# A change to a kernel

A Trainium2 kernel in Tile. Each change is traced through the code before it is run; then its result is given, and at the end why.

## The inputs

From the reference program:

~~~python
D_MODEL = 1024
BATCH = 1
SEQ = 2048
DEPTH = 1
N_MIXERS = 4
D_FF = 4 * D_MODEL
RMS_EPS = 1e-6
CONV_KERNEL = 31
SHORT_CONV = 3
FOX_HEADS = 16
FOX_HEAD_DIM = D_MODEL // FOX_HEADS
Q_BLOCK = 128
GLA_HEADS = 4
GLA_DK = D_MODEL // 2
GLA_DV = D_MODEL
GLA_DK_HEAD = GLA_DK // GLA_HEADS
GLA_DV_HEAD = GLA_DV // GLA_HEADS
GLA_GATE_RANK = 16
GLA_TAU = 16.0
GLA_CHUNK = 64
kernel_name = "interleaved_conv_fox_gla_hybrid"
_drawn_inputs = setup_inputs
def setup_inputs(seed: int = 0) -> dict:
    key = jax.random.key(seed)
    ks = iter(jax.random.split(key, 40))
    f32 = jnp.float32
    def nrm(shape, scale):
        return jax.random.normal(next(ks), shape, f32) * scale
    def gain(shape):
        return 1.0 + nrm(shape, 0.05)
    nA, nB, nC, nD = (_layers_of(m) for m in range(N_MIXERS))
    D = D_MODEL
    return {
        "x": nrm((BATCH, SEQ, D), 1.0),
        "mix_norm": gain((DEPTH, D)),
        "mlp_norm": gain((DEPTH, D)),
        "mlp_w1": nrm((DEPTH, D, D_FF), D ** -0.5),
        "mlp_w2": nrm((DEPTH, D_FF, D), D_FF ** -0.5),
        "a_w_in": nrm((nA, D, 2 * D), D ** -0.5),
        "a_b_in": nrm((nA, 2 * D), 0.02),
        "a_conv_w": nrm((nA, CONV_KERNEL, D), CONV_KERNEL ** -0.5),
        "a_conv_b": nrm((nA, D), 0.02),
        "a_ln_g": gain((nA, D)),
        "a_ln_b": nrm((nA, D), 0.02),
        "a_w_out": nrm((nA, D, D), D ** -0.5),
        "a_b_out": nrm((nA, D), 0.02),
        "b_w_in": nrm((nB, D, 3 * D), D ** -0.5),
        "b_conv_w": nrm((nB, SHORT_CONV, D), SHORT_CONV ** -0.5),
        "b_w_out": nrm((nB, D, D), D ** -0.5),
        "c_w_qkv": nrm((nC, D, 3 * D), D ** -0.5),
        "c_q_norm": gain((nC, FOX_HEAD_DIM)),
        "c_k_norm": gain((nC, FOX_HEAD_DIM)),
        "c_w_f": nrm((nC, D, FOX_HEADS), 0.1 * D ** -0.5),
        "c_b_f": 2.0 + nrm((nC, FOX_HEADS), 1.0),
        "c_w_out": nrm((nC, D, D), D ** -0.5),
        "d_w_in": nrm((nD, D, 2 * GLA_DK + 2 * GLA_DV), D ** -0.5),
        "d_w_g1": nrm((nD, D, GLA_GATE_RANK), D ** -0.5),
        "d_w_g2": nrm((nD, GLA_GATE_RANK, GLA_DK), GLA_GATE_RANK ** -0.5),
        "d_b_g": nrm((nD, GLA_DK), 0.02),
        "d_o_norm": gain((nD, GLA_DV_HEAD)),
        "d_w_out": nrm((nD, GLA_DV, D), GLA_DV ** -0.5),
    }
def setup_inputs(seed=0):
    import zlib
    import numpy as np
    out = dict(_drawn_inputs(seed))
    spreads = {}
    factors = {'a_b_in': 4.834, 'a_conv_b': 2.802, 'a_ln_b': 5.095, 'a_b_out': 3.09}
    for name, (base, spread) in spreads.items():
        noise = np.random.default_rng([zlib.crc32(name.encode()), seed]).standard_normal(out[name].shape)
        drawn = base * np.exp(spread * noise) if base else spread * noise
        out[name] = __import__('jax').numpy.asarray(drawn.astype(out[name].dtype))
    for name, factor in factors.items():
        out[name] = (out[name] * factor).astype(out[name].dtype)
    return out
~~~

## The kernel

This version passes the check below. Parts that the changes do not touch are left out, as marked.

~~~python
from contextlib import ExitStack
import numpy as np
import concourse.bass as bass
import concourse.tile as tile
from concourse import mybir
from concourse._compat import with_exitstack
from concourse.masks import make_identity
F32 = mybir.dt.float32
F32R = mybir.dt.float32r
AF = mybir.ActivationFunctionType
ALU = mybir.AluOpType
PSUM = bass.MemoryType.PSUM
P = 128
D = 1024
S = 2048
F = 4096
TAPS = 31
HALO = TAPS - 1
EPS = 1e-6
T = 512
NB = S // T
KD = D // P
NF = F // P
G = 4
# ... lines 25 to 31 stand in the diff
NV = 64
@with_exitstack
def conformer_mlp(ctx: ExitStack, tc, xT, w_in, w_out, w1, w2, vecs, conv_w, outT):
    nc = tc.nc
    pool = lambda name, **k: ctx.enter_context(tc.tile_pool(name=name, **k))
    const = pool("const", bufs=1)
    dram = pool("dram", bufs=1, space=bass.MemoryType.DRAM)
    psl = pool("psl", bufs=1, space=PSUM)
    front = ctx.enter_context(ExitStack())
    acts = sb = front.enter_context(tc.tile_pool(name="sb", bufs=1))
    n_act, n_tmp = 2 * KD, 4
    psp = front.enter_context(tc.tile_pool(name="psp", bufs=5, space=PSUM))
    psc = front.enter_context(tc.tile_pool(name="psc", bufs=2, space=PSUM))
    vec = const.tile([P, NV], F32, name="vec")
    nc.sync.dma_start(vec, vecs)
    cw = const.tile([P, KD, TAPS], F32, name="cw")
    nc.sync.dma_start(cw, conv_w)
    ident = const.tile([P, P], F32, name="ident")
    make_identity(nc, ident)
    nc.vector.tensor_scalar_mul(ident, ident, float(D))
    inv = const.tile([P, P], F32, name="inv")
    nc.vector.memset(inv, 1.0 / D)
    inv_r = const.tile([P, P], F32R, name="inv_r")
    nc.scalar.copy(inv_r, inv)
    mhalf = const.tile([P, NB], F32, name="mhalf")
    nc.gpsimd.memset(mhalf, -0.5)
    def v(col):
        return vec[:, col : col + 1]
    def halves(hl, src, eng):
        nc.scalar.copy(hl[:, 0, :], src)
        eng.tensor_sub(hl[:, 1, :], src, hl[:, 0, :].bitcast(F32))
    def act_tile():
        return acts.tile([P, 2, T], F32R, name="act", tag="act", bufs=n_act)
    def hid_tile():
        return sb.tile([P, 2, T], F32R, name="hid", tag="hid", bufs=2 * G)
    def act_split(src, eng=nc.vector):
        hl = act_tile()
        halves(hl, src, eng)
        return hl
    def hid_split(src, eng=nc.vector):
        hl = hid_tile()
        halves(hl, src, eng)
        return hl
    def raw_w():
        return sb.tile([P, KD * P], F32, name="raw", tag="raw", bufs=2)
    def w_tile():
# ... lines 78 to 84 stand in the diff
            return hl[:, a, at : at + P]
        return w
    def load_w(src, eng=nc.vector):
        raw, hl = raw_w(), w_tile()
        nc.sync.dma_start(raw, src)
        halves(hl, raw, eng)
        return lambda k, a: hl[:, a, k * P : (k + 1) * P]
    tasks = []
    def poll():
        for t in list(tasks):
            t[1] -= 1
            while t[1] <= 0:
                n = next(t[0], None)
                if n is None:
                    tasks.remove(t)
                    break
                t[1] = n
    def spawn(gen):
        tasks.append([gen, 1])
        return tasks[-1]
    def finish(t):
        for _ in t[0]:
            pass
        if t in tasks:
            tasks.remove(t)
    def mm(ps, w, xs):
        for k, x in enumerate(xs):
            for i, (a, b) in enumerate(((0, 0), (0, 1), (1, 0))):
                nc.tensor.matmul(
                    ps,
                    lhsT=w(k, a),
                    rhs=x[:, b, :],
                    start=k == 0 and i == 0,
                    stop=k == len(xs) - 1 and i == 2,
                )
            poll()
    def bank():
        return psp.tile([P, T], F32, name="ps", tag="ps")
    def halo_tile():
        return sb.tile([P, HT], F32, name="h", tag="h", bufs=2 * KD)
    def tmp(name, ln=False):
        return sb.tile([P, T], F32, name=name, tag="lt" if ln else "t", bufs=3 if ln else n_tmp)
    def stream(name, src, n=T, tag="st"):
        t = sb.tile([P, HT], F32, name=name, tag=tag, bufs=3)
        nc.sync.dma_start(t[:, :n], src)
        return t[:, :n]
    def x_tile(k, b):
        return stream("xt", xT[k * P : (k + 1) * P, b * T : (b + 1) * T])
    def stat_buf(ln, name, dtype):
        tag, bufs = ("lstat", 3) if ln else ("stat", 4)
        return sb.tile([P, T], dtype, name=name, tag=tag, bufs=bufs)
    class Stats:
        def __init__(self, ln, eng=nc.gpsimd):
            self.ln, self.eng, self.acc = ln, eng, None
        def bank(self):
            return psl.tile([P, T], F32, name="lps", tag="lps")
        def buf(self, name, dtype=F32):
            return stat_buf(self.ln, name, dtype)
        def add(self, k, t, eng=None):
            eng = eng or self.eng
            if k == 0:
                self.acc = t
            elif k == 1:
                out = self.buf("acc")
                eng.tensor_add(out, self.acc, t)
                self.acc = out
            else:
                eng.tensor_add(self.acc, self.acc, t)
        def add_square(self, k, t, eng=None):
            q = tmp("sq", self.ln)
            nc.scalar.activation(q, t, AF.Square)
            self.add(k, q, eng)
        def mean(self):
            with tc.high_priority():
                pm = self.bank()
                nc.tensor.matmul(pm, lhsT=inv, rhs=self.acc, start=True, stop=True)
                out = self.buf("mean")
                nc.scalar.copy(out, pm)
            return out
        def token_rstd(self):
# ... lines 165 to 173 left out
            with tc.high_priority():
                var = sb.tile([P, T // P], F32, name="var", tag="var", bufs=2)
                nc.vector.tensor_scalar_add(var, pv[:, : T // P], EPS)
                r = sb.tile([P, T // P], F32, name="r", tag="r", bufs=2)
                nc.gpsimd.tensor_tensor(r, var, mhalf, op=ALU.pow)
                rr = sb.tile([P, 2, T // P], F32R, name="rr", tag="rr", bufs=2)
# ... lines 180 to 182 left out
                for i in range(2):
                    dg.append(self.buf("dg", F32R))
                    for t in range(T // P):
                        half = rr[:, i, t : t + 1].bitcast(F32)
                        nc.vector.tensor_scalar_mul(dg[i][:, t * P : (t + 1) * P], ident, half)
            return dg
        def spread(self, dg):
# ... lines 190 to 192 left out
            with tc.high_priority():
                out = self.buf("rstd")
                nc.scalar.copy(out, pr)
# ... lines 196 to 199 left out
        def rstd_later(self, wait, gap):
            yield wait
            dg = self.token_rstd()
            yield gap
# ... lines 204 to 208 left out
    def scaled(k, x):
        hl = act_tile()
        nc.scalar.mul(hl[:, 0, :], x, v(V_MIX + k))
        nc.vector.scalar_tensor_tensor(
            hl[:, 1, :], x, v(V_MIX + k), hl[:, 0, :].bitcast(F32), ALU.mult, ALU.subtract
        )
        return hl
    def normed(k, x, rs, sp):
        xn = tmp("xn")
        nc.vector.scalar_tensor_tensor(xn, x, v(V_MIX + k), rs, ALU.mult, ALU.mult)
        return sp(xn)
    tails = [const.tile([P, HALO], F32, name=f"tail{j}") for j in range(KD)]
    spill = [[dram.tile([P, HALO + T], F32, name=f"spill{j}_{i}") for i in range(2)] for j in range(KD)]
    conv_out = [[dram.tile([P, T], F32, name=f"conv{j}_{i}") for i in range(2)] for j in range(KD)]
    def glu_weights(j, eng=nc.gpsimd):
        return [load_w(w_in[c], eng) for c in (j, KD + j)]
    def glu_weights_early(j, eng):
        out = []
        for c in (j, KD + j):
            raw = raw_w()
            nc.sync.dma_start(raw, w_in[c])
            hl = [hid_split(raw[:, h * T : (h + 1) * T], eng) for h in range(2)]
            out.append(lambda k, a, hl=hl: hl[k // 4][:, a, k % 4 * P : (k % 4 + 1) * P])
        return out
    def glu_mm(w, xs):
        pa, pg = bank(), bank()
        mm(pa, w[0], xs)
        mm(pg, w[1], xs)
        return pa, pg
    def glu(j, b, pa, pg, rs=None):
        sg = tmp("sg")
        if rs is None:
            nc.scalar.activation(sg, pg, AF.Sigmoid, bias=v(V_BIN + KD + j))
        else:
            nc.vector.tensor_mul(sg, pg, rs)
            nc.scalar.activation(sg, sg, AF.Sigmoid, bias=v(V_BIN + KD + j))
            ar = tmp("ar")
            nc.vector.tensor_mul(ar, pa, rs)
            pa = ar
        keep = b < 2
        h = halo_tile() if keep else sb.tile([P, HT], F32, name="hs", tag="st", bufs=3)
        nc.vector.scalar_tensor_tensor(h[:, HALO : HALO + T], pa, v(V_BIN + j), sg, ALU.add, ALU.mult)
        if b == 0:
            nc.gpsimd.memset(h[:, :HALO], 0.0)
        else:
            nc.scalar.copy(h[:, :HALO], tails[j])
        if b < NB - 1:
            nc.scalar.copy(tails[j], h[:, T : T + HALO])
# ... lines 257 to 259 left out
    def conv(j, h):
        acc = psc.tile([P, T], F32, name="cacc", tag="cacc")
        nc.vector.tensor_scalar(acc, h[:, 0:T], cw[:, j, 0:1], v(V_CB + j), ALU.mult, ALU.add)
        for k in range(1, TAPS):
            out = acc if k < TAPS - 1 else h[:, HALO : HALO + T]
            nc.vector.scalar_tensor_tensor(out, h[:, k : k + T], cw[:, j, k : k + 1], acc, ALU.mult, ALU.add)
        return h[:, HALO : HALO + T]
    def normalised(j, xc, rs):
        y = tmp("y", True)
        nc.vector.tensor_mul(y, xc, rs)
# ... lines 270 to 272 left out
    def conv_kept(hs):
        st = Stats(True)
        for j in range(KD):
            st.add(j, conv(j, hs[j]))
        return st
    def ln_kept(hs, st):
        mu = st.mean()
        for j in range(KD):
            xc = hs[j][:, HALO : HALO + T]
            nc.vector.tensor_sub(xc, xc, mu)
            st.add_square(j, xc, nc.vector)
        rs = st.rstd()
        return [act_split(normalised(j, hs[j][:, HALO : HALO + T], rs)) for j in range(KD)]
    def ln_spilled(i):
        st = Stats(True)
        for j in range(KD):
            c = conv(j, stream("hc", spill[j][i], HT, "hc"))
            st.add(j, c)
            nc.sync.dma_start(conv_out[j][i], c)
        mu = st.mean()
        for j in range(KD):
            c = stream("c", conv_out[j][i], tag="hc")
            nc.vector.tensor_sub(c, c, mu)
            st.add_square(j, c, nc.vector)
            nc.sync.dma_start(conv_out[j][i], c)
        rs = st.rstd()
        for j in range(KD):
            s = normalised(j, stream("xc", conv_out[j][i], tag="hc"), rs)
            nc.sync.dma_start(conv_out[j][i], s)
    def project(b, ss, eng=nc.vector):
        x2, xs = [], []
        st = Stats(False)
        for m in range(KD):
            w = load_w(w_out[m], eng)
            ps = bank()
            mm(ps, w, ss)
            o = halo_tile()[:, :T]
            nc.vector.scalar_tensor_tensor(o, ps, v(V_BO + m), x_tile(m, b), ALU.add, ALU.add)
            x2.append(o)
            st.add_square(m, o)
        def norm():
            rs = yield from st.rstd_later(WAIT, GAP)
            for m in range(KD):
                xn = tmp("xn2")
                nc.vector.scalar_tensor_tensor(xn, x2[m], v(V_MLP + m), rs, ALU.mult, ALU.mult)
                xs.append(act_split(xn))
                yield 1
        return x2, xs, spawn(norm())
    def mlp_up(g, xs, eng=nc.vector):
        hid = [[] for _ in xs]
        for j in range(G):
            w = load_w(w1[g * G + j], eng)
            for i, x in enumerate(xs):
                ps = bank()
                mm(ps, w, x)
                r = tmp("relu")
                nc.scalar.activation(r, ps, AF.Relu)
                s = tmp("s2")
                nc.scalar.activation(s, r, AF.Square)
                hid[i].append(hid_split(s))
        return hid
    def mlp_down(g, blocks, hid, x2, eng=nc.vector):
        for m in range(KD):
            if m % 2 == 0:
                w = load_w2(g, m, eng)
            for i, b in enumerate(blocks):
                ps = bank()
                mm(ps, lambda k, a: w(m % 2, k, a), hid[i])
                nc.vector.tensor_add(x2[i][m], x2[i][m], ps)
                if g == NG - 1:
                    nc.sync.dma_start(outT[m * P : (m + 1) * P, b * T : (b + 1) * T], x2[i][m])
    def mlp(g, blocks, x2, xs, eng=nc.vector):
        mlp_down(g, blocks, mlp_up(g, xs, eng), x2, eng)
    xs, hs = {b: [] for b in range(NB)}, {0: [], 1: []}
    raws, first = [raw_w(), raw_w()], [w_tile(), w_tile()]
    x0 = []
    for k in range(KD):
        x0.append(x_kept(k, 0))
        if k % 4 == 0:
            for i in range(2):
                part = slice(k * P, (k + 4) * P)
                nc.sync.dma_start(raws[i][:, part], w_in[i * KD][:, part])
                halves(first[i][:, :, part], raws[i][:, part], nc.vector)
        xs[0].append(scaled(k, x0[k]))
    ws = [[lambda k, a, hl=hl: hl[:, a, k * P : (k + 1) * P] for hl in first]]
    def start(b, x, out):
        st = Stats(False, nc.vector)
        for k in range(KD):
            st.add_square(k, x[k])
        rs = yield from st.rstd_later(*START[b])
        out.append(rs)
        if b:
            for k in range(KD):
                xs[b].append(normed(k, x[k], rs, act_split))
                yield 1
    rs0 = []
    t0 = spawn(start(0, x0, rs0))
    poll()
    ws.append(glu_weights_early(1, nc.vector))
    x1 = [x_kept(k, 1) for k in range(KD)]
    pss = [glu_mm(ws[0], xs[0])]
    t1 = spawn(start(1, x1, []))
    ws.append(glu_weights_early(2, nc.gpsimd))
    pss.append(glu_mm(ws[1], xs[0]))
    finish(t0)
    hs[0] += [glu(j, 0, *pss[j], rs0[0]) for j in range(2)]
    hs[0].append(glu(2, 0, *glu_mm(ws[2], xs[0]), rs0[0]))
    finish(t1)
    hs[1] += [glu(j, 1, *glu_mm(ws[j], xs[1])) for j in range(3)]
    def late(b, sp):
        st = Stats(False)
        for k in range(KD):
            st.add_square(k, x_tile(k, b))
            yield LATE
        rs = yield from st.rstd_later(WAIT, GAP)
        for k in range(KD):
            xs[b].append(normed(k, x_tile(k, b), rs, lambda t: sp(t, nc.gpsimd)))
            yield LATE
    t2 = spawn(late(2, hid_split))
    for j in range(3, KD):
        w = glu_weights(j)
        hs[0].append(glu(j, 0, *glu_mm(w, xs[0]), rs0[0]))
        if j == 6:
            finish(t2)
            t3 = spawn(late(3, act_split))
        hs[1].append(glu(j, 1, *glu_mm(w, xs[1])))
    finish(t3)
    def glu_late(j):
        w = glu_weights(j)
        for b in (2, 3):
            glu(j, b, *glu_mm(w, xs[b]))
    for j in range(KD - 1):
        glu_late(j)
    ss = ln_kept(hs[0], conv_kept(hs[0]))
    a2, a, t = project(0, ss, nc.gpsimd)
    glu_late(KD - 1)
    finish(t)
    for g in range(4):
        mlp(g, [0], [a2], [a], nc.gpsimd)
    hid = mlp_up(4, [a], nc.gpsimd)
    ss = ln_kept(hs[1], conv_kept(hs[1]))
    b2, b, t = project(1, ss, nc.gpsimd)
    mlp_down(4, [0], hid, [a2], nc.gpsimd)
    finish(t)
    for g in range(5):
        mlp(g, [1], [b2], [b], nc.gpsimd if g == 0 else nc.vector)
    for g in range(5, NG):
        mlp(g, [0, 1], [a2, b2], [a, b])
    for i in range(2):
        ln_spilled(i)
    front.close()
    def reopened(name, stack, **k):
# ... lines 425 to 440 stand in the diff
        return sb.tile([P, 2, T], F32, name=name, tag="pair", bufs=4)
    def stat_buf(ln, name, dtype):
        return sb.tile([P, 2, T], dtype, name=name, tag="pair", bufs=4)[:, 0, :]
    def pair_tile(name):
        return pair(name)[:, 0, :]
    def xbank():
        return psp.tile([P, T], F32, name="px", tag="ps", bufs=3)
    def ybank():
# ... lines 449 to 478 stand in the diff
                    skip_group_check=True,
                )
            poll()
    x2_pairs = [[dram.tile([P, 2, T], F32, name=f"x2_{b}_{m}") for m in range(KD // 2)] for b in range(2)]
    def x2d(b, m):
# ... lines 484 to 491 stand in the diff
            w = w0 if w0 and m == 0 else load_plain(w_out[m])
# ... lines 493 to 499 stand in the diff
        return spawn(norm(st))
    def x_normed(b, m, rs, xn):
        x = loaded(x2d(b, m), "x2")
# ... lines 503 to 516 stand in the diff
        for k in range(HK):
            b11, b21 = n0[k][:, 0, :], n0[k][:, 1, :]
            b12 = x_normed(1, k, rs, mid_tile("n1"))
            t1, t2 = mid_tile("t1"), mid_tile("t2")
# ... lines 521 to 548 stand in the diff
        nc.scalar.activation(c, c if src is None else src, AF.Relu)
        nc.scalar.activation(c, c, AF.Square)
        return c
# ... lines 552 to 578 stand in the diff
            nc.sync.dma_start(self.early, self.c1)
        def resume(self):
# ... lines 581 to 588 stand in the diff
                return added(ps, self.c1, t)
# ... lines 590 to 615 stand in the diff
            nc.gpsimd.tensor_sub(t1, c12, c11)
            nc.gpsimd.tensor_sub(t2, c22, t1)
            nc.gpsimd.tensor_sub(c12, c22, c12)
            nc.gpsimd.tensor_sub(t4, c21, t2)
            for n, t in (("T1", t1), ("T2", t2), ("T3", c12), ("T4", t4)):
                self.keep(n, t)
# ... lines 622 to 627 stand in the diff
    finish(tb)
    last = None
    for u in quads:
        if u.early:
            u.resume()
# ... lines 633 to 645 stand in the diff
        u.p7()
# ... lines 647 to 722 stand in the diff
    k, m = w.shape
    t = w.reshape(k // (group * P), group, P, m // (side * P), side, P).transpose(0, 3, 2, 4, 1, 5)
    return np.ascontiguousarray(t.reshape(k // (group * P), m // (side * P), P, side * group * P))
def _cols(a):
    return a.reshape(-1, P).T
def kernel(**inputs):
    import concourse.bacc as bacc
    from concourse.bass_utils import run_bass_kernel_spmd
    a = {k: np.asarray(v) for k, v in inputs.items()}
    arrays = {
        "xT": np.ascontiguousarray(a["x"][0].T),
        "w_in": _tiles(a["a_w_in"][0], KD)[0],
# ... lines 735 to 742 stand in the diff
                    _cols(a[n][0])
                    for n in ("mix_norm", "a_b_in", "a_conv_b", "a_ln_g", "a_ln_b", "a_b_out", "mlp_norm")
                ],
                axis=1,
            )
# ... lines 748 to 754 stand in the diff
    ]
    args.append(nc.dram_tensor("outT", (D, S), F32, kind="ExternalOutput").ap())
    with tile.TileContext(nc) as tc:
        conformer_mlp(tc, *args)
    r = run_bass_kernel_spmd(nc, [{f"in_{n}": x for n, x in arrays.items()}], core_ids=[0])
    return np.ascontiguousarray(r.results[0]["outT"].T)[None]
~~~

## The check

Each version is built for the chip and then run in the instruction-level simulator with its race detector on. The run must end, and the outputs must be finite and agree with the reference within bounds. A version can fail by a data race, a semaphore race, a deadlock, NaN or inf, wrong values, a read of memory that it has not written, or a refusal by the build. The simulator fills memory that was never written with NaN and refuses most reads of bytes that still belong to an earlier tile. Tile gives a tile its slot at its first write; tiles of one tag take their slots in the order in which the code first writes them, while other ready work may be reordered; a deadlock over slots is found when the kernel is built.

## Change 1, to the kernel above

~~~diff
--- before.py
+++ after.py
@@ -25,7 +25,7 @@
 NG = NF // G
 WAIT, GAP, LATE = 7, 9, 2
 EARLY = 12
-N_WQ, N_LD, N_CC = 6, 5, 6
+N_LD = 5
 START = ((8, 6), (18, 6))
 HT = HALO + T
 V_MIX, V_BIN, V_CB, V_LG, V_LB, V_BO, V_MLP = 0, 8, 24, 32, 40, 48, 56
@@ -78,7 +78,7 @@
         return sb.tile([P, 2, KD * P], F32R, name="w", tag="w", bufs=3)
     def load_w2(g, m, eng=nc.vector):
         raw, hl = raw_w(), w_tile()
-        nc.sync.dma_start(raw.rearrange("p (s c) -> p s c", s=4), w2[g, m // 4][:, :, m // 2 % 2, :])
+        nc.sync.dma_start(raw.rearrange("p (s c) -> p s c", s=4), w2[g // 2, m // 4][:, :, g % 2, m // 2 % 2, :])
         halves(hl, raw, eng)
         def w(x, k, a):
             at = (2 * x + k % 2) * 2 * P + k // 2 * P
@@ -425,16 +425,30 @@
         return stack.enter_context(tc.tile_pool(name=name, bufs=1, reuse_waits="tile", **k))
     psp = reopened("psb", ctx, space=PSUM)
     low, wts, high, mid, top, sb = [reopened(n, ctx) for n in ("low", "wts", "high", "mid", "top", "sb2")]
-    n_act = {"low": 16, "high": 13}
     taken = [0]
-    def act_tile(name="act"):
-        n = taken[0] % 29
+    def act_pair(name="act"):
+        n = taken[0] % 14
         taken[0] += 1
-        side = "high" if n < 13 else "low"
-        pool_ = high if n < 13 else low
-        return pool_.tile([P, 2, T], F32R, name=name, tag=side, bufs=n_act[side])
+        side, pool_, bufs = ("high", high, 6) if n < 6 else ("low", low, 8)
+        return pool_.tile([P, 2, 2, T], F32R, name=name, tag=side, bufs=bufs)
+    class Split:
+        def __init__(self):
+            self.pairs = []
+        def add(self, src):
+            k = len(self.parts())
+            if k % 2 == 0:
+                self.pairs.append([act_pair(), 0])
+            self.pairs[-1][1] += 1
+            halves(self.parts()[k], src, nc.vector)
+        def add_pair(self, src):
+            t = act_pair()
+            self.pairs.append([t, 2])
+            nc.scalar.copy(t[:, 0], src)
+            nc.vector.tensor_sub(t[:, 1], src, t[:, 0].bitcast(F32))
+        def parts(self):
+            return [t[:, :, i, :] for t, n in self.pairs for i in range(n)]
     def mid_tile(name):
-        return mid.tile([P, T], F32, name=name, tag="m", bufs=6)
+        return mid.tile([P, T], F32, name=name, tag="m", bufs=4)
     def tmp(name, ln=False):
         return mid_tile(name)
     def pair(name):
@@ -449,30 +463,34 @@
         return psp.tile([P, T], F32, name="py", tag="py", bufs=2)
     def zbank():
         return psp.tile([P, T], F32, name="pz", tag="pz", bufs=2)
-    def w_split(src, eng):
-        hl = wts.tile([P, 2, T], F32R, name="wq", tag="wq", bufs=N_WQ)
-        nc.scalar.copy(hl[:, 0, :], src)
-        eng.tensor_sub(hl[:, 1, :], src, hl[:, 0, :].bitcast(F32))
+    def w_split(src, eng=nc.vector):
+        n = src.shape[-1]
+        tag, bufs = ("wq", 2) if n == 2 * T else ("wh", 4)
+        hl = wts.tile([P, 2, n], F32R, name="w", tag=tag, bufs=bufs)
+        nc.scalar.copy(hl[:, 0, :n], src)
+        eng.tensor_sub(hl[:, 1, :n], src, hl[:, 0, :n].bitcast(F32))
         return hl
     def raw_wq(src):
         t = top.tile([P, 2 * T], F32, name="rawq", tag="rawq", bufs=4)
-        nc.sync.dma_start(t if src.shape == t.shape else t.rearrange("p (s q c) -> p s q c", s=2, q=2), src)
+        nc.sync.dma_start(t if src.shape == t.shape else t.rearrange("p (k q c) -> p k q c", k=2, q=2), src)
         return t
-    def small(pool_, name, bufs, tag=None):
-        return pool_.tile([P, T], F32, name=name, tag=tag or name, bufs=bufs)
+    def sum_tile(name):
+        return mid.tile([P, 2 * T], F32, name=name, tag="s", bufs=2)
+    def wide(name):
+        return wts.tile([P, 2, T], F32, name=name, tag="ld", bufs=N_LD)
     def loaded(src, name="ld"):
-        t = small(wts, name, N_LD, tag="ld")
+        t = wide(name)
+        if len(src.shape) == 2:
+            t = t[:, 0, :]
         nc.sync.dma_start(t, src)
         return t
-    def out_tile():
-        return small(wts, "cc", N_CC)
-    def product(ps, hl, xs, off=0, first=True):
+    def product(ps, hl, xs, offs, first=True):
         n = len(xs)
-        for k, x in enumerate(xs):
+        for k, (off, x) in enumerate(zip(offs, xs)):
             for i, (a, b) in enumerate(((0, 0), (0, 1), (1, 0))):
                 nc.tensor.matmul(
                     ps,
-                    lhsT=hl[:, a, off + k * P : off + (k + 1) * P],
+                    lhsT=hl[:, a, off : off + P],
                     rhs=x[:, b, :],
                     start=first and k == 0 and i == 0,
                     stop=k == n - 1 and i == 2,
@@ -484,8 +502,8 @@
         return x2_pairs[b][m // 4 * 2 + m % 2][:, m // 2 % 2, :]
     def load_plain(src):
         raw = raw_wq(src)
-        hl = [w_split(raw[:, h * T : (h + 1) * T], (nc.vector, nc.gpsimd)[h]) for h in range(2)]
-        return lambda k, a: hl[k // 4][:, a, k % 4 * P : (k % 4 + 1) * P]
+        hl = w_split(raw)
+        return lambda k, a: hl[:, a, k * P : (k + 1) * P]
     def project_spilled(b, ss, norm, w0=None):
         st = Stats(False)
         for m in range(KD):
@@ -493,7 +511,7 @@
             ps = xbank()
             mm(ps, w, ss)
             xt = loaded(xT[m * P : (m + 1) * P, (b + 2) * T : (b + 3) * T], "xt")
-            o = out_tile()
+            o = wide("x2")[:, 0, :]
             nc.vector.scalar_tensor_tensor(o, ps, v(V_BO + m), xt, ALU.add, ALU.add)
             nc.sync.dma_start(x2d(b, m), o)
             st.add_square(m, o)
@@ -503,14 +521,16 @@
         nc.vector.scalar_tensor_tensor(xn, x, v(V_MLP + m), rs, ALU.mult, ALU.mult)
         return xn
     HK = KD // 2
-    form = {n: [None] * HK for n in ("B11", "B21", "B22", "T1", "T2", "T3", "T4")}
+    form = {n: Split() for n in ("B11", "B21", "B22", "T1", "T2", "T3", "T4")}
     n0 = [None] * HK
     def norm_first(st):
         rs = yield from st.rstd_later(WAIT, GAP)
         for k in range(HK):
-            n0[k] = act_tile("n0").bitcast(F32)
+            if k % 2 == 0:
+                both = act_pair("n0").bitcast(F32)
+                n0[k : k + 2] = both[:, 0], both[:, 1]
             for y in range(2):
-                form["B11" if y == 0 else "B21"][k] = act_split(x_normed(0, y * HK + k, rs, n0[k][:, y, :]))
+                form["B11" if y == 0 else "B21"].add(x_normed(0, y * HK + k, rs, n0[k][:, y, :]))
                 yield 1
     def norm_second(st):
         rs = yield from st.rstd_later(WAIT, GAP)
@@ -521,28 +541,32 @@
             nc.vector.tensor_sub(t1, b12, b11)
             b22 = x_normed(1, HK + k, rs, b11)
             nc.vector.tensor_sub(t2, b22, t1)
-            form["T2"][k] = act_split(t2)
-            form["T1"][k] = act_split(t1)
+            form["T2"].add(t2)
+            form["T1"].add(t1)
             yield 4
             nc.vector.tensor_sub(b12, b22, b12)
-            form["T3"][k] = act_split(b12)
+            form["T3"].add(b12)
             nc.vector.tensor_sub(b21, b21, t2)
             yield 4
         for k in range(HK):
-            form["B22"][k] = act_split(n0[k][:, 0, :])
-            form["T4"][k] = act_split(n0[k][:, 1, :])
+            form["B22"].add(n0[k][:, 0, :])
+            form["T4"].add(n0[k][:, 1, :])
             yield 4
+    def second_input(i):
+        ss = Split()
+        for j in range(KD):
+            ss.add(loaded(conv_out[j][i], "s"))
+        return ss.parts()
     with tc.high_priority():
         w0 = load_plain(w_out[0])
-        ss = [act_split(loaded(conv_out[j][0], "s")) for j in range(KD)]
+        ss = second_input(0)
     ta = project_spilled(0, ss, norm_first, w0)
-    ss = [act_split(loaded(conv_out[j][1], "s")) for j in range(KD)]
-    tb = project_spilled(1, ss, norm_second)
+    tb = project_spilled(1, second_input(1), norm_second)
     finish(ta)
     NQ = NF // 2
-    hid_d = [{n: dram.tile([P, T], F32, name=f"h{n}_{q}") for n in form} for q in range(NQ)]
-    def added(ps, t, out=None):
-        out = out_tile() if out is None else out
+    hid_d = [{n: dram.tile([P, 4, T], F32, name=f"h{n}_{g}") for n in form} for g in range(NQ // 4)]
+    IN_ORDER = [k * P for k in range(HK)]
+    def added(ps, t, out):
         nc.vector.tensor_add(out, ps, t)
         return out
     def squared_relu(c, src=None):
@@ -552,27 +576,46 @@
     class Quad:
         def __init__(self, q):
             self.q, self.early = q, False
+        def kept(self, n):
+            return hid_d[self.q // 4][n][:, self.q % 4, :]
         def keep(self, n, t):
-            nc.sync.dma_start(hid_d[self.q][n], t)
+            nc.sync.dma_start(self.kept(n), t)
+        def product(self, ps, half, n, first=True):
+            w, off = half
+            product(ps, w, form[n].parts(), [off + k for k in IN_ORDER], first)
         def high(self):
             self.a1 = raw_wq(w1[2 * self.q])
             self.x = xbank()
+        def split_high(self):
+            w = w_split(self.a1)
+            self.w11, self.w12 = (w, 0), (w, T)
         def sums(self):
             a2 = raw_wq(w1[2 * self.q + 1])
-            a11, a12, a21, self.a22 = self.a1[:, :T], self.a1[:, T:], a2[:, :T], a2[:, T:]
-            self.s1, self.s2 = mid_tile("s1"), mid_tile("s2")
-            nc.vector.tensor_add(self.s1, a21, self.a22)
-            nc.vector.tensor_sub(self.s2, self.s1, a11)
+            a11, a12, a21, a22 = self.a1[:, :T], self.a1[:, T:], a2[:, :T], a2[:, T:]
+            self.s = sum_tile("s")
+            s2, s1 = self.s[:, :T], self.s[:, T:]
+            nc.vector.tensor_add(s1, a21, a22)
+            nc.vector.tensor_sub(s2, s1, a11)
             nc.vector.tensor_sub(a21, a11, a21)
-            self.s3, self.s4 = a21, a12
+            self.s4, self.a2, self.s2 = a12, a2, s2
+        def split_sums(self):
+            w = w_split(self.s)
+            self.ws2, self.ws1 = (w, 0), (w, T)
+        def split_low(self):
+            self.ws3 = w_split(self.a2[:, :T]), 0
+        def split_last(self):
+            nc.vector.tensor_sub(self.s4, self.s4, self.s2)
+            self.ws4 = w_split(self.s4), 0
+            self.w22 = w_split(self.a2[:, T:]), 0
         def p1(self):
-            product(self.x, w_split(self.a1[:, :T], nc.vector), form["B11"])
+            self.product(self.x, self.w11, "B11")
             self.c1 = pair_tile("p1")
             nc.scalar.copy(self.c1, self.x)
         def p2(self):
             y = ybank()
-            product(y, w_split(self.a1[:, T:], nc.vector), form["B21"])
-            self.c11 = squared_relu(added(y, self.c1))
+            self.product(y, self.w12, "B21")
+            self.ca = wide("ca")
+            self.c11 = squared_relu(added(y, self.c1, self.ca[:, 0, :]))
             self.keep("B11", self.c11)
         def leave(self):
             self.early = dram.tile([P, T], F32, name=f"p1_{self.q}")
@@ -581,8 +624,9 @@
             self.high()
             self.c1 = pair_tile("p1")
             nc.sync.dma_start(self.c1, self.early)
-            self.c11 = out_tile()
-            nc.sync.dma_start(self.c11, hid_d[self.q]["B11"])
+            self.ca = wide("ca")
+            self.c11 = self.ca[:, 0, :]
+            nc.sync.dma_start(self.c11, self.kept("B11"))
         def copied(self, ps, name):
             t = pair_tile(name)
             if self.early:
@@ -590,26 +634,27 @@
             nc.scalar.copy(t, ps)
             return t
         def p6(self):
-            product(self.x, w_split(self.s2, nc.vector), form["T2"], first=bool(self.early))
+            self.product(self.x, self.ws2, "T2", first=bool(self.early))
             self.u2 = self.copied(self.x, "u2")
-            nc.vector.tensor_sub(self.s4, self.s4, self.s2)
         def p5(self):
             self.z = zbank()
-            product(self.z, w_split(self.s1, nc.vector), form["T1"])
+            self.product(self.z, self.ws1, "T1")
             self.c5 = self.copied(self.z, "p5")
         def p7(self):
-            product(self.x, w_split(self.s3, nc.vector), form["T3"], first=False)
-            self.c22 = squared_relu(added(self.x, self.c5))
+            self.product(self.x, self.ws3, "T3", first=False)
+            self.cb = wide("cb")
+            self.c22 = squared_relu(added(self.x, self.c5, self.cb[:, 0, :]))
             self.keep("B22", self.c22)
         def p3(self):
-            product(self.z, w_split(self.s4, nc.gpsimd), form["B22"], first=False)
-            self.c12 = squared_relu(added(self.z, self.u2))
+            self.product(self.z, self.ws4, "B22", first=False)
+            self.c12 = squared_relu(added(self.z, self.u2, self.cb[:, 1, :]))
         def p4(self):
-            product(self.x, w_split(self.a22, nc.gpsimd), form["T4"], first=False)
+            self.product(self.x, self.w22, "T4", first=False)
+            c21 = self.ca[:, 1, :]
             if self.early:
-                c21 = squared_relu(added(self.x, self.c1))
+                squared_relu(added(self.x, self.c1, c21))
             else:
-                c21 = squared_relu(out_tile(), self.x)
+                squared_relu(c21, self.x)
             self.keep("B21", c21)
             c11, c12, c22 = self.c11, self.c12, self.c22
             t1, t2, t4 = [mid_tile(n) for n in ("h1", "h2", "h4")]
@@ -622,6 +667,7 @@
     quads = [Quad(q) for q in range(NQ)]
     for u in quads[:EARLY]:
         u.high()
+        u.split_high()
         u.p1()
         u.p2()
         u.leave()
@@ -633,13 +679,17 @@
             u.sums()
         else:
             u.high()
+            u.split_high()
             u.sums()
             u.p1()
         if last:
             last.p3()
+        u.split_sums()
         if not u.early:
             u.p2()
+        u.split_low()
         u.p6()
+        u.split_last()
         if last:
             last.p4()
         u.p5()
@@ -647,76 +697,81 @@
         last = u
     last.p3()
     last.p4()
-    ORDER = (("A11", "B11"), ("A12", "B21"), ("S2", "T2"), ("S1", "T1"), ("S3", "T3"), ("S4", "B22"), ("A22", "T4"))
-    def copied(ts, name):
-        t = pair(name)
-        for i, ps in enumerate(ts):
-            nc.scalar.copy(t[:, i, :], ps)
-        return t
+    ORDER = ("B11", "B21", "T2", "T1", "T3", "B22", "T4")
     def hidden(g):
         out = {}
-        for n in (b for _, b in ORDER):
-            out[n] = [act_split(loaded(hid_d[2 * g + k][n])) for k in range(2)]
+        for n in ORDER:
+            s = Split()
+            for k in range(0, 4, 2):
+                s.add_pair(loaded(hid_d[g][n][:, k : k + 2, :]))
+            out[n] = s.parts()
         return out
     def blocks(g, o):
-        a1, a2 = [raw_wq(w2[g, o][:, 2 * i : 2 * i + 2]) for i in range(2)]
-        a11, a12, a21, a22 = a1[:, :T], a1[:, T:], a2[:, :T], a2[:, T:]
-        s1, s2 = mid_tile("s1"), mid_tile("s2")
-        out = {"A11": w_split(a11, nc.vector), "A12": w_split(a12, nc.vector)}
+        a11, a12, a21, a22 = [raw_wq(w2[g, o][:, i]) for i in range(4)]
+        s1, s2 = sum_tile("s1"), sum_tile("s2")
+        yield w_split(a11)
+        yield w_split(a12)
         nc.vector.tensor_add(s1, a21, a22)
         nc.vector.tensor_sub(s2, s1, a11)
-        out["S2"] = w_split(s2, nc.vector)
-        out["S1"] = w_split(s1, nc.vector)
+        yield w_split(s2)
         nc.vector.tensor_sub(a21, a11, a21)
-        out["S3"] = w_split(a21, nc.vector)
+        yield w_split(s1)
         nc.vector.tensor_sub(a12, a12, s2)
-        out["S4"] = w_split(a12, nc.vector)
-        out["A22"] = w_split(a22, nc.vector)
-        return out
-    def both(tiles, name, hs, w, first=True):
+        yield w_split(a21)
+        yield w_split(a12)
+        yield w_split(a22)
+    def both(tiles, hs, w, first=True):
         for i, ps in enumerate(tiles):
-            product(ps, w, hs, off=i * 2 * P, first=first)
+            product(ps, w, hs, [k // 2 * T + i * 2 * P + k % 2 * P for k in range(4)], first)
+    steps = NG // 2
     h = hidden(0)
-    for g in range(NG):
+    for g in range(steps):
+        end = g == steps - 1
         for o in range(2):
-            end = g == NG - 1
-            def out(x, n, ts, t):
-                at = x2_pairs[n][2 * o + x]
-                if end:
-                    base = pair("c")
-                    nc.sync.dma_start(base, at)
-                c = t if t is not None and not end else pair("c")
+            def base(x, n):
+                t = wide("x2")
+                nc.sync.dma_start(t, x2_pairs[n][2 * o + x])
+                return t
+            def kept(ts, name, x, n):
+                t = pair(name)
+                x2 = base(x, n) if end else None
                 for i, ps in enumerate(ts):
-                    if t is not None:
-                        nc.vector.tensor_add(c[:, i, :], ps, t[:, i, :])
-                    elif end:
-                        nc.vector.tensor_add(base[:, i, :], ps, base[:, i, :])
+                    if end:
+                        nc.vector.tensor_add(t[:, i, :], ps, x2[:, i, :])
                     else:
-                        nc.scalar.copy(c[:, i, :], ps)
-                    if end:
-                        m = 4 * o + 2 * i + x
-                        if t is not None:
-                            nc.gpsimd.tensor_add(base[:, i, :], base[:, i, :], c[:, i, :])
-                        nc.sync.dma_start(outT[m * P : (m + 1) * P, (n + 2) * T : (n + 3) * T], base[:, i, :])
+                        nc.scalar.copy(t[:, i, :], ps)
+                return t
+            def out(x, n, t, ts=()):
+                for i, ps in enumerate(ts):
+                    nc.vector.tensor_add(t[:, i, :], ps, t[:, i, :])
                 if not end:
-                    nc.gpsimd.dma_start(at, c, accum_op=ALU.add)
+                    nc.gpsimd.dma_start(x2_pairs[n][2 * o + x], t, accum_op=ALU.add)
+                    return
+                for i in range(2):
+                    m = 4 * o + 2 * i + x
+                    nc.sync.dma_start(outT[m * P : (m + 1) * P, (n + 2) * T : (n + 3) * T], t[:, i, :])
             ws = blocks(g, o)
             px, py, pz = [[f() for _ in range(2)] for f in (xbank, ybank, zbank)]
-            both(px, "P1", h["B11"], ws["A11"])
-            p1 = copied(px, "p1")
-            both(py, "P2", h["B21"], ws["A12"])
-            out(0, 0, py, p1)
-            both(px, "P6", h["T2"], ws["S2"], first=False)
-            u2 = copied(px, "u2")
-            both(pz, "P5", h["T1"], ws["S1"])
-            p5 = copied(pz, "p5")
-            both(px, "P7", h["T3"], ws["S3"], first=False)
-            out(1, 1, px, p5)
-            both(pz, "P3", h["B22"], ws["S4"], first=False)
-            out(0, 1, pz, u2)
-            both(px, "P4", h["T4"], ws["A22"], first=False)
-            out(1, 0, px, None)
-            if o == 0 and g < NG - 1:
+            w = [next(ws) for _ in range(3)]
+            both(px, h["B11"], w[0])
+            p1 = kept(px, "p1", 0, 0)
+            w.append(next(ws))
+            both(py, h["B21"], w[1])
+            out(0, 0, p1, py)
+            w.append(next(ws))
+            both(px, h["T2"], w[2], first=False)
+            u2 = kept(px, "u2", 0, 1)
+            w.append(next(ws))
+            both(pz, h["T1"], w[3])
+            p5 = kept(pz, "p5", 1, 1)
+            w.append(next(ws))
+            both(px, h["T3"], w[4], first=False)
+            out(1, 1, p5, px)
+            both(pz, h["B22"], w[5], first=False)
+            out(0, 1, u2, pz)
+            both(px, h["T4"], w[6], first=False)
+            out(1, 0, kept(px, "c", 1, 0))
+            if o == 0 and not end:
                 nxt = hidden(g + 1)
         h = nxt
 def _tiles(w, group, side=1):
@@ -735,8 +790,8 @@
         "w_out": _tiles(a["a_w_out"][0], KD)[0],
         "w1": _tiles(a["mlp_w1"][0], KD)[0],
         "w2": np.ascontiguousarray(
-            a["mlp_w2"][0].reshape(NG, 2, 2, P, 2, 2, 2, P).transpose(0, 4, 3, 6, 2, 5, 1, 7)
-        ).reshape(NG, 2, P, 4, 2, 2 * P),
+            a["mlp_w2"][0].reshape(NG // 2, 2, 2, 2, P, 2, 2, 2, P).transpose(0, 5, 4, 7, 3, 1, 6, 2, 8)
+        ).reshape(NG // 2, 2, P, 4, 2, 2, 2 * P),
         "vecs": np.ascontiguousarray(
             np.concatenate(
                 [
@@ -748,7 +803,7 @@
         ),
         "conv_w": np.ascontiguousarray(a["a_conv_w"][0].reshape(TAPS, KD, P).transpose(2, 1, 0)),
     }
-    nc = bacc.Bacc("TRN2", target_bir_lowering=False, num_devices=1, dynamic_dma_scratch_size=8192)
+    nc = bacc.Bacc("TRN2", target_bir_lowering=False, num_devices=1, dynamic_dma_scratch_size=4096)
     args = [
         nc.dram_tensor(f"in_{n}", x.shape, mybir.dt.from_np(x.dtype), kind="ExternalInput").ap()
         for n, x in arrays.items()
~~~

### Trace

1. The hunks, in order.
 - Constants: `N_WQ`, `N_CC` go; `N_LD = 5` stays.
 - `load_w2`: indexes `w2[g // 2, m // 4][:, :, g % 2, m // 2 % 2, :]`.
 - Activation pool: 29 tiles of [P,2,T] (high 13, low 16) become 14 tiles of [P,2,2,T] (high 6, low 8). A class `Split` fills them, two parts to a tile. `mid_tile` falls from 6 to 4.
 - Weights: tag "wq" gets 2 buffers of [P,2,1024], "wh" 4 of [P,2,512]. `wide` takes tag "ld" at [P,2,T]; `sum_tile` is new; "cc" goes.
 - `product` takes a list of offsets.
 - `load_plain` makes one split; `project_spilled` writes `o` into a wide tile.
 - `form`, `n0`, `norm_first`, `norm_second`, `second_input`: all go through `Split` and `act_pair`.
 - `hid_d`: 4 DRAM tiles per form, [P,4,T]; `Quad` methods split their weights in separate steps.
 - Down phase: 4 steps in place of 8, `blocks` a generator, `kept`/`out` rewritten.
 - Host `w2` layout; DMA scratch 8192 to 4096.

2. `w2` layout. NG = 4096/128/4 = 8, so rows reshape to (4,2,2,2,128) = 4096 and columns to (2,2,2,128) = 1024. The transpose gives (g, o, p, [col, row], row, col, [row, P]), that is (4,2,128,4,2,2,256). `load_w2` indexes the two size-2 dims and is left with [128,4,256], which is what `raw.rearrange("p (s c) -> p s c", s=4)` needs. In the down phase `w2[g, o][:, i]` is [128,2,2,256], matching `"p (k q c)"` with k=2, q=2. `both` reads at `k // 2 * T + i * 2 * P + k % 2 * P`: at most 512+256+128 = 896, plus 128 = 1024. In bounds.

3. SBUF total after `front.close()`. low 8·8192 = 65536; high 6·8192 = 49152; wq 2·8192 = 16384; wh 4·4096 = 16384; ld 5·4096 = 20480; m 4·2048 = 8192; s 2·4096 = 8192; rawq 4·4096 = 16384; pair 4·4096 = 16384. The sum is 217088. Constants: vec 256, cw 992, three 512 tiles 1536, mhalf 16, tails 8·120 = 960, about 3.8 KB; var, r and rr are under 200. The total is near 221100. The Trainium skill gives 224 KiB of active bytes per partition (229376); less a 4096 scratch that is 225280. It fits, unless left-out lines add tiles.

4. `Split.add`. First call: `parts()` is empty, k=0, a pair is appended with count 0, raised to 1, and `parts()[0]` is `t[:, :, 0, :]`, shape [P,2,T]. Second call: k=1, no new tile, part 1. Third: k=2, new tile. So each `Split` of four parts takes two tiles, at its first and third `add`. `halves` writes both halves of a part. Sound in shape.

5. Count the calls to `act_pair` by `taken`, with n = taken % 14, n < 6 high, else low.
 - `second_input(0)`: 8 parts, calls 0 to 3, high.
 - `second_input(1)`: evaluated before `project_spilled(1, ...)` starts, calls 4, 5 (high) and 6, 7 (low).
 - `norm_first`, HK = 4: k=0 takes n0a (8), B11a (9), B21a (10); k=1 takes none; k=2 takes n0b (11), B11b (12), B21b (13). All six are low, and low is now full with its 8.
 
 Its tasks are polled from the matmuls of `project_spilled(1)`, or run out by `finish(ta)`. The order is the same either way.

6. `norm_second`, first loop: k=0 takes T2a (14), T1a (15), T3a (16); k=2 takes T2b (17), T1b (18), T3b (19). These have n = 0..5, high. The six high tiles before them are the four `ss` pairs of project 0 and two of project 1, all dead once the projections are done. No blockage here.

7. `norm_second`, last loop. k=0: B22a (20, n=6) and T4a (21, n=7), low. They replace calls 6 and 7, the dead `ss` pairs. k=1: second parts, no tile. k=2: B22b (22, n=8), low; then T4b (23, n=9), low. Which low tiles are free for those two?
 - n0a holds `n0[0]`, `n0[1]`. Its last readers are `form["B22"].add(n0[1][:, 0, :])` and `form["T4"].add(n0[1][:, 1, :])` at k=1, so it is free for B22b.
 - B11a, B11b, B21a, B21b: four tiles still to be read by quads.
 - B22a, T4a, B22b: three tiles just written.
 - n0b holds `n0[2]`, `n0[3]`, which k=2 and k=3 have yet to read.
 
 That is 4+3+1 = 8 of the 8 low slots. T4b is a ninth.

8. Can anything release one of the eight before T4b is first written? n0b: its remaining readers include `form["T4"].add(n0[2][:, 1, :])`, which is the very write that opens T4b, and `form["T4"].add(n0[3][:, 1, :])`, whose destination is part 1 of T4b. A tile is released only after all its accessors, and `both` is one tile for both k values. So T4b waits for n0b, and n0b's release waits for T4b. That closes on itself.

9. Could B11 or B21 be released early instead? Early quads 0 to 11 run `p1` and `p2` before `finish(tb)`, but NQ = 4096/128/2 = 16. Quads 12 to 15 take the branch without `resume` and call `u.p1()` and `u.p2()`, which read `form["B11"]` and `form["B21"]`. They follow quads 0 to 11 in code, whose `p4` reads `form["T4"]` and `p3` reads `form["B22"]`. Each quad takes an `xbank()`, tag "ps" with bufs=3, in code order, held until its `p4`. Quad 12 cannot get a bank until quads before it have finished `p4`, which needs T4b. Reordering ready work does not help: B11 and B21 cannot be freed first. B22a, T4a and B22b are likewise held for later `p3` and `p4`.

10. Would the high tag help? T4b asks for n=9, tag "low". High is filled by T1, T2 and T3, six live tiles, so moving it would not give a free tile either: 14 form tiles plus n0b make 15 against 14. The old code had 7·4 = 28 form tiles and 29 slots, and its n0 tiles were freed one k at a time. The spare slot for the last copy is what the new count lacks.

11. Remaining places. The accumulating DMA into `x2_pairs` has the same [P,2,T] shape as before. `hidden` pairs slices k:k+2 of `hid_d[g][n]`, every column of which is written by `keep` for q = 4g..4g+3. `add_pair` gives [P,2,T] to both halves of the tile. PSUM tags are unaltered, 3+2+2 plus "lps" = 8 banks. Nothing here comes before the slot cycle.

12. Weighing: no space refusal follows from the sums and the operands seen are legal. The slot cycle on tag "low" at T4b is certain on every schedule, because the order of first writes in a tag follows the code and no holder can be freed. The build should report it as a deadlock while placing `form["T4"]`'s second pair.

Verdict before the run: it deadlocks (chance of passing: 4 in 100).

### Result

The version deadlocked.

~~~text
DeadlockException: Deadlock detected!
Tile act_10528 (needed by I-10529, InstTensorCopy from kernel.py::61) is waiting for a slot of tag 'low' of pool 'low' (bufs=8); all of that tag's slots are held by act_10475, act_10478, act_10525, act_9828, act_9837, act_9863, act_9872, n0_9859.
Tile p5_11007 (needed by I-11008, InstTensorTensor from kernel.py::570) is waiting for a slot of tag 'pair' of pool 'sb2' (bufs=4); all of that tag's slots are held by p1_10729, p1_10801, p1_10915, u2_10958.
Tile px_11028 (needed by I-11060, InstMatmult from kernel.py::491) is waiting for a slot of tag 'ps' of pool 'psb' (bufs=3); all of that tag's slots are held by px_10728, px_10800, px_10914.
Tile w_11057 (needed by I-11058, InstTensorCopy from kernel.py::470) is waiting for a slot of tag 'wh' of pool 'wts' (bufs=4); all of that tag's slots are held by w_10763, w_10850, w_10961, w_10964.
Tile rawq_11254 (needed by I-11255, InstDMACopy from kernel.py::475) is waiting for a slot of tag 'rawq' (without tag= or offset=, a tile's tag is its name) of pool 'top' (bufs=4); all of that tag's slots are held by rawq_11026, rawq_11033, rawq_11140, rawq_11147.
Tile pz_11222 (needed by I-11223, InstMatmult from kernel.py::491) is waiting for a slot of tag 'pz' (without tag= or offset=, a tile's tag is its name) of pool 'psb' (bufs=2); all of that tag's slots are held by pz_10994, pz_11108.
If the tiles on a line above must be live at the same time, raise bufs= for their tag or give some of them another tag.
  line 812, in kernel: with tile.TileContext(nc) as tc:
~~~

## Trying a fix

Steps 7 and 8 found this: `act_10528` is the second pair of T4, and of the eight "low" holders only `n0_9859` could be freed. The repair can finish its reads before `act_10528` opens; two "m" tiles can carry them. The other lines wait behind `p4`.

~~~diff
--- before.py
+++ after.py
@@ -549,7 +549,12 @@
             nc.vector.tensor_sub(b21, b21, t2)
             yield 4
-        for k in range(HK):
-            form["B22"].add(n0[k][:, 0, :])
-            form["T4"].add(n0[k][:, 1, :])
+        for k in range(0, HK, 2):
+            held = [mid_tile("t4") for _ in range(2)]
+            for i in range(2):
+                form["B22"].add(n0[k + i][:, 0, :])
+                nc.vector.tensor_copy(held[i], n0[k + i][:, 1, :])
+            yield 4
+            for t in held:
+                form["T4"].add(t)
             yield 4
     def second_input(i):
~~~

Each n0 pair now has its last read before the T4 pair opens, so B22b takes the slot of the first n0 pair and T4b that of the second: eight low tiles at most. The copies need two of four "m" slots, after the T forms have released theirs, and no new space. The values stay the same. The main risk is a fault hidden until now in the quads, the down phase, or the halved DMA scratch. Chance of passing: 80 in 100.

The patched version passed the check.

The pass confirms that the slot cycle is gone and that the counts behind it hold; the patched version was not run on a chip. The patch cures the fault and keeps the paired tiles. It gives up four extra vector copies and two "m" tiles held per pair of k. By the count in step 7, T4's first pair takes a dead slot, so copying for k 2 and 3 alone would likely do; no run tested that.

## Why change 1 failed

The rule is that of slots: a tile gets its slot at its first write, in code order within a tag, and, by the trace's premise, which the message fits, a slot comes free only after its tile's last reader. A write that opens a tile therefore cannot read the one tile whose slot it waits for, nor can a later write into the opened tile. Before the change, the `n0` tiles were freed one k at a time, so at the last first write the 28 form tiles and the last `n0` tile fitted the 29 slots exactly.

On a chip. The build stops while the instructions are being ordered, so no program exists and nothing reaches a chip.

The trace in hindsight. Step 7 decided it, with eight holders in "low" and a ninth tile asked for by T4's second pair; step 8 closed the cycle through n0. One detail of step 9 is false: "Each quad takes an `xbank()`, tag "ps" with bufs=3, in code order, held until its `p4`". Quads 0 to 11 take two, one in the early loop, last read by the copy in `p1`, and one in `resume`; only the second lasts to `p4`. The conclusion stands. Step 3 recounts to 217088 plus about 3.9 KB, and allowed for left-out lines; the patched version adds no tile slot and passed the build. Step 10's 15 against 14 recounts right.

To carry over. When scratch tiles and results that must stay live share one tag and are merged into larger tiles, count the live tiles at each first write, and check whether the write that needs a slot, or a later write into the same new tile, reads the tile whose slot it needs.
